# A change to a kernel

A Trainium2 kernel in Tile. Each change is traced through the code before it is run; then its result is given, and at the end why.

## The inputs

From the reference program:

~~~python
D_MODEL = 1024
BATCH = 1
SEQ = 1024
DEPTH = 1
N_META = 16
D_MIX = D_MODEL
D_ATTN = D_MIX // 2
D_CONV = D_MIX - D_ATTN
ATTN_HEADS = 4
HEAD_DIM = D_ATTN // (2 * ATTN_HEADS)
V_HEAD_DIM = 2 * HEAD_DIM
ROPE_DIM = HEAD_DIM // 4
ROPE_THETA = 500000.0
CONV_WIDTH = 31
D_FF = 4 * D_MODEL
Q_BLOCK = 128
EPS = 1e-6
N_Q_COLS = ATTN_HEADS * 2 * HEAD_DIM
N_K_COLS = ATTN_HEADS * 2 * HEAD_DIM
N_V_COLS = ATTN_HEADS * V_HEAD_DIM
N_C_COLS = 2 * D_CONV
D_IN = N_Q_COLS + N_K_COLS + N_V_COLS + N_C_COLS
kernel_name = "hymba_diffattn_conformer_hybrid"
_drawn_inputs = setup_inputs
def setup_inputs(seed: int = 0) -> dict:
    key = jax.random.key(seed)
    ks = jax.random.split(key, 20)
    f = jnp.float32
    n = lambda k, shape, s: (jax.random.normal(k, shape, f) * s).astype(f)
    return {
        "x": n(ks[0], (BATCH, SEQ, D_MODEL), 1.0),
        "meta_tokens": n(ks[1], (N_META, D_MODEL), 1.0),
        "norm1_gain": 1.0 + n(ks[2], (DEPTH, D_MODEL), 0.02),
        "w_in": n(ks[3], (DEPTH, D_MODEL, D_IN), D_MODEL ** -0.5),
        "q_norm_gain": 1.0 + n(ks[4], (DEPTH, HEAD_DIM), 0.02),
        "k_norm_gain": 1.0 + n(ks[5], (DEPTH, HEAD_DIM), 0.02),
        "lambda_q1": n(ks[6], (DEPTH, HEAD_DIM), 0.1),
        "lambda_k1": n(ks[7], (DEPTH, HEAD_DIM), 0.1),
        "lambda_q2": n(ks[8], (DEPTH, HEAD_DIM), 0.1),
        "lambda_k2": n(ks[9], (DEPTH, HEAD_DIM), 0.1),
        "subln_gain": 1.0 + n(ks[10], (DEPTH, V_HEAD_DIM), 0.02),
        "conv_w": n(ks[11], (DEPTH, CONV_WIDTH, D_CONV), CONV_WIDTH ** -0.5),
        "conv_b": n(ks[12], (DEPTH, D_CONV), 0.02),
        "conv_ln_gain": 1.0 + n(ks[13], (DEPTH, D_CONV), 0.02),
        "conv_ln_bias": n(ks[14], (DEPTH, D_CONV), 0.02),
        "w_out": n(ks[15], (DEPTH, D_MIX, D_MODEL), D_MIX ** -0.5),
        "norm2_gain": 1.0 + n(ks[16], (DEPTH, D_MODEL), 0.02),
        "w_up": n(ks[17], (DEPTH, D_MODEL, D_FF), D_MODEL ** -0.5),
        "w_down": n(ks[18], (DEPTH, D_FF, D_MODEL), D_FF ** -0.5),
    }
def setup_inputs(seed=0):
    import zlib
    import numpy as np
    out = dict(_drawn_inputs(seed))
    spreads = {}
    factors = {'norm1_gain': 2.851,
     'q_norm_gain': 6.126,
     'k_norm_gain': 5.251,
     'lambda_q1': 4.294,
     'lambda_k2': 8.0,
     'subln_gain': 5.054,
     'conv_b': 4.123,
     'conv_ln_gain': 6.486,
     'conv_ln_bias': 7.658,
     'norm2_gain': 3.51}
    for name, (base, spread) in spreads.items():
        noise = np.random.default_rng([zlib.crc32(name.encode()), seed]).standard_normal(out[name].shape)
        drawn = base * np.exp(spread * noise) if base else spread * noise
        out[name] = __import__('jax').numpy.asarray(drawn.astype(out[name].dtype))
    for name, factor in factors.items():
        out[name] = (out[name] * factor).astype(out[name].dtype)
    return out
~~~

## The kernel

This version passes the check below.

~~~python
import math
from contextlib import ExitStack
import concourse.bass as bass
import concourse.tile as tile
from concourse import mybir
from concourse.masks import make_identity
from concourse._compat import with_exitstack
F32 = mybir.dt.float32
F32R = mybir.dt.float32r
BF16 = mybir.dt.bfloat16
AF = mybir.ActivationFunctionType
ALU = mybir.AluOpType
AX = mybir.AxisListType
P = 128
D = 1024
NT = 8
NMETA = 16
NPOS = NMETA + NT * P
NH = 4
HD = 64
TAPS = 31
NF = 4096
EPS = 1e-6
NSLOT = 8
MASKED = -1e30
LATER = -200000
LOOK = 2
UQB = 3
FIN = 3
VPOS = 3
SPOS = (4, 6)
APOS = 1
CACT = [-5] * 4 + [-3] * 4
VBANK = "xsxxxxxxx"
C0 = 3
CS = 1.0
W0 = 18
AOUT = (19, 22, 23, 24, 28, 29, 30, 31)
KLAG = 1
KACT = False
YD = 4
LNA = (0, 1, 2, 3, 4, 5, 6, 7)
LNS = (0, 2)
CSP = 3
BLAG = 1
PRI = -150
WG = (True, True)
QG = False
WR = 2
@with_exitstack
def hybrid_layer_kernel(
    ctx: ExitStack,
    tc: tile.TileContext,
    x: bass.AP,
    meta: bass.AP,
    w_in: bass.AP,
    q_gain: bass.AP,
    k_gain: bass.AP,
    lams: bass.AP,
    cols: bass.AP,
    taps: bass.AP,
    rope: bass.AP,
    ngains: bass.AP,
    w_out: bass.AP,
    w_up: bass.AP,
    w_down: bass.AP,
    out: bass.AP,
):
    nc = tc.nc
    V, S, T, G = nc.vector, nc.scalar, nc.tensor, nc.gpsimd
    cp = ctx.enter_context(tc.tile_pool(name="cp", bufs=1))
    sp = ctx.enter_context(tc.tile_pool(name="sp", bufs=3))
    big = ctx.enter_context(tc.tile_pool(name="big", bufs=NSLOT))
    dr = ctx.enter_context(tc.tile_pool(name="dr", bufs=1, space=bass.MemoryType.DRAM))
    trp = ctx.enter_context(tc.tile_pool(name="trp", bufs=2, space=bass.MemoryType.PSUM))
    ps_a = tc.tile_pool(name="ps_a", bufs=6, space=bass.MemoryType.PSUM, reuse_waits="tile")
    pa = ps_a.__enter__()
    def slot(shape, dt, name):
        return big.tile(shape, dt, tag="slot", name=name)
    def tmp(shape, dt, name):
        return sp.tile(shape, dt, tag="tmp", name=name, bufs=4)
    def small(shape, name, bufs=2):
        return sp.tile(shape, F32, tag=name, name=name, bufs=bufs)
    def tr_bank(name):
        return trp.tile([P, 4, P], F32, tag="tr", name=name)
    RS = G
    warm = cp.tile([P, 1], F32, tag="warm", name="warm")
    G.memset(warm, 0.0)
    S.activation(warm, warm, AF.Exp)
    ident = cp.tile([P, P], F32, tag="ident", name="ident")
    make_identity(nc, ident)
    identb = cp.tile([P, P], BF16, tag="identb", name="identb")
    V.tensor_copy(identb, ident)
    maskb = cp.tile([P, P], BF16, tag="maskb", name="maskb")
    G.memset(maskb, 0.0)
    G.affine_select(out=maskb, in_=maskb, compare_op=ALU.is_ge, fill=MASKED, base=0,
                    pattern=[[-1, P]], channel_multiplier=1)
    mhalf = cp.tile([P, 8], F32, tag="mhalf", name="mhalf")
    G.memset(mhalf, -0.5)
    def rsqrt_of(dst, ss, eps):
        parts, n = ss.shape
        ms = small([P, 8], "ms", 4)[:parts, :n]
        RS.tensor_scalar(ms, ss, eps, None, ALU.add)
        G.tensor_tensor(out=dst, in0=ms, in1=mhalf[:parts, :n], op=ALU.pow)
    def split(hi, lo, src, eng=None):
        S.activation(hi, src, AF.Copy)
        (eng or V).tensor_tensor(out=lo, in0=src, in1=hi.bitcast(F32), op=ALU.subtract)
    def load_row(w, src, k, gain=None, eng=None):
        raw = sp.tile([P, 512], F32, tag="raw", name="raw", bufs=4)
        nc.sync.dma_start(raw, src[k * P:(k + 1) * P, :])
        if gain is None:
            split(w[:, 0, k, :], w[:, 1, k, :], raw, eng)
        else:
            g = gain[:, k:k + 1]
            S.activation(w[:, 0, k, :], raw, AF.Identity, scale=g)
            V.scalar_tensor_tensor(w[:, 1, k, :], raw, g, w[:, 0, k, :].bitcast(F32), ALU.mult, ALU.subtract)
    def load_half(src, name, gain=None, pool=None):
        w = (pool or wpool[0]).tile([P, 2, 4, 512], F32R, tag="slot", name=name)
        for k in range(4):
            load_row(w, src, k, gain)
        return w
    def load_in(g, pools=(None, None)):
        return [load_half(w_in[512 * hf:512 * hf + 512, 512 * g:512 * g + 512], f"w{g}{hf}",
                          gains[:, 0, 4 * hf:4 * hf + 4], pools[hf]) for hf in range(2)]
    wpool = [None]
    wp_a = tc.tile_pool(name="wp_a", bufs=2, reuse_waits="tile")
    wpool[0] = wp_a.__enter__()
    yt_pool = tc.tile_pool(name="yt_pool", bufs=1, side="right", reuse_waits="tile")
    ytp = yt_pool.__enter__()
    cv_pool = tc.tile_pool(name="cv_pool", bufs=1, side="right", reuse_waits="tile")
    cvp = cv_pool.__enter__()
    xm = cp.tile([P, 8, 48], F32R, tag="xm", name="xm")
    G.memset(xm.bitcast(F32), 0.0)
    mraw = slot([NMETA, D], F32, "mraw")
    nc.sync.dma_start(mraw, meta)
    xs = [slot([P, 4, D], F32, f"xs{g}") for g in range(2)]
    for t in range(2):
        nc.sync.dma_start(xs[0][:, t, :], x[t * P:(t + 1) * P, :])
    gains = cp.tile([P, 2, 8], F32, tag="gains", name="gains")
    nc.sync.dma_start(gains, ngains)
    xT = []
    for c in range(4):
        xT.append(slot([P, 2, 8, 260], F32R, f"xT{c}"))
    def xcol(t):
        return 4 + P * (t % 2)
    def norm_tile(src, parts, dst):
        ss = small([P, 1], "ss")
        junk = sp.tile([P, D], BF16, tag="tmp", name="junk", bufs=4)
        S.activation(junk[:parts, :], src, AF.Square, accum_out=ss[:parts])
        rs = small([P, 1], "rs")
        rsqrt_of(rs[:parts], ss[:parts], D * EPS)
        V.tensor_scalar(src, src, rs[:parts, 0:1], D ** 0.5, ALU.mult, ALU.mult)
        for hf in range(2):
            bank = tr_bank("xtr")
            for q in range(4):
                k = hf * 4 + q
                T.transpose(bank[:, q, :parts], src[:, k * P:(k + 1) * P], ident[:parts, :parts])
            dst(hf, bank)
    def meta_dst(hf, bank):
        ks = slice(4 * hf, 4 * hf + 4)
        split(xm[:, ks, 0:NMETA], xm[:, ks, 32:32 + NMETA], bank[:, :, :NMETA])
    norm_tile(mraw, NMETA, meta_dst)
    xmf = xm.bitcast(F32)
    for c in range(4):
        for part in range(2):
            o = 32 * part + 4 * c
            V.tensor_copy(xT[c][:, part, :, 0:4], xmf[:, :, o:o + 4])
    def x_tile(t):
        def tok_dst(hf, bank):
            c0 = xcol(t)
            split(xT[t // 2][:, 0, 4 * hf:4 * hf + 4, c0:c0 + P],
                  xT[t // 2][:, 1, 4 * hf:4 * hf + 4, c0:c0 + P], bank)
        norm_tile(xs[t // 4][:, t % 4, :], P, tok_dst)
    x_tile(0)
    x_tile(1)
    wu = [load_in(3)]
    for t in range(2, 8):
        nc.sync.dma_start(xs[t // 4][:, t % 4, :], x[t * P:(t + 1) * P, :])
    for t in range(2, 8):
        x_tile(t)
    cvec = cp.tile([P, 4, 4], F32, tag="cvec", name="cvec")
    nc.sync.dma_start(cvec, cols)
    cw = cvp.tile([P, 4, TAPS], F32, tag="cw", name="cw")
    nc.sync.dma_start(cw, taps)
    V.tensor_scalar(cw, cw, 0.5, None, ALU.mult)
    lnh = cp.tile([P, 2, 4], F32, tag="lnh", name="lnh")
    V.tensor_scalar(lnh[:, 0, :], cvec[:, :, 1], 0.5, None, ALU.mult)
    V.tensor_scalar(lnh[:, 1, :], cvec[:, :, 2], 0.5, None, ALU.mult)
    gsub = cp.tile([P, 1], F32, tag="gsub", name="gsub")
    V.tensor_scalar(gsub, cvec[:, 0, 3:4], (1.0 - 0.2) * P ** 0.5, None, ALU.mult)
    gq = tmp([P, HD], F32, "gq")
    gk = tmp([P, HD], F32, "gk")
    nc.sync.dma_start(gq, q_gain.partition_broadcast(P))
    nc.sync.dma_start(gk, k_gain.partition_broadcast(P))
    rtab = tmp([P, 9, 2, 8], F32, "rtab")
    nc.sync.dma_start(rtab, rope)
    tab_pool = tc.tile_pool(name="tab_pool", bufs=1, side="right", reuse_waits="tile")
    tbp = tab_pool.__enter__()
    qtab = tbp.tile([P, 9, 2, 16], F32, tag="qtab", name="qtab")
    ktab = tbp.tile([P, 9, 2, 16], F32, tag="ktab", name="ktab")
    for tab, g in ((qtab, gq), (ktab, gk)):
        for half in range(2):
            gh = g[:, 8 * half:8 * half + 8].unsqueeze(1).broadcast_to([P, 9, 8])
            V.tensor_tensor(out=tab[:, :, 0, 8 * half:8 * half + 8], in0=rtab[:, :, 0, :], in1=gh, op=ALU.mult)
            V.tensor_tensor(out=tab[:, :, 1, 8 * half:8 * half + 8], in0=rtab[:, :, 1, :], in1=gh, op=ALU.mult)
        V.tensor_scalar(tab[:, :, 1, 8:16], tab[:, :, 1, 8:16], -1.0, None, ALU.mult)
    V.tensor_scalar(qtab, qtab, HD ** 0.5, None, ALU.mult)
    gqk = cp.tile([P, HD], F32, tag="gqk", name="gqk")
    V.memset(gqk, 1.0)
    V.tensor_tensor(out=gqk[:, 16:], in0=gq[:, 16:], in1=gk[:, 16:], op=ALU.mult)
    V.tensor_scalar(gqk[:, 16:], gqk[:, 16:], HD ** 0.5, None, ALU.mult)
    lraw = tmp([P, 4, HD], F32, "lraw")
    nc.sync.dma_start(lraw, lams.partition_broadcast(P))
    lpr = tmp([P, 2, HD], F32, "lpr")
    V.tensor_tensor(out=lpr, in0=lraw[:, 0:2, :], in1=lraw[:, 2:4, :], op=ALU.mult)
    lsum = cp.tile([P, 2], F32, tag="lsum", name="lsum")
    V.tensor_reduce(lsum, lpr, axis=AX.X, op=ALU.add)
    lexp = cp.tile([P, 2], F32, tag="lexp", name="lexp")
    S.activation(lexp, lsum, AF.Exp)
    nlam = cp.tile([P, 1], F32, tag="nlam", name="nlam")
    V.tensor_tensor(out=nlam, in0=lexp[:, 1:2], in1=lexp[:, 0:1], op=ALU.subtract)
    V.tensor_scalar(nlam, nlam, -(0.8 - 0.6 * math.exp(-0.3 * 0)), None, ALU.add)
    NK = NPOS // 2
    KO = NMETA // 2
    csum = cvp.tile([P, 4, 15], F32, tag="csum", name="csum")
    V.tensor_tensor(out=csum, in0=cw[:, :, 30:1:-2], in1=cw[:, :, 29::-2], op=ALU.add)
    cb2 = cvp.tile([P, 4], F32, tag="cb2", name="cb2")
    V.tensor_scalar(cb2, cvec[:, :, 0], 2.0, None, ALU.mult)
    yt = ytp.tile([P, 4, NPOS], F32, tag="yt", name="yt")
    def fir(dst, src, k0, tap, n, bias, ka, kb):
        if bias is None:
            S.activation(dst[:, ka - k0:kb - k0], src[:, ka:kb], AF.Copy, scale=tap(0))
        else:
            S.activation(dst[:, ka - k0:kb - k0], src[:, ka:kb], AF.Identity, bias=bias, scale=tap(0))
        for d in range(1, n):
            lo = max(ka, d)
            o = dst[:, lo - k0:kb - k0]
            V.scalar_tensor_tensor(o, src[:, lo - d:kb - d], tap(d), o, ALU.mult, ALU.add)
    cab = {}
    def conv_taps(j, ka, kb, which):
        hb = yt[:, j, :].rearrange("p (s k) -> p s k", s=2)
        def even(d):
            return cw[:, j, TAPS - 1 - 2 * d:TAPS - 2 * d]
        def odd(d):
            return cw[:, j, TAPS - 2 - 2 * d:TAPS - 1 - 2 * d]
        def both(d):
            return csum[:, j, d:d + 1] if d < 15 else even(d)
        with tc.high_priority(offset=LATER):
            if ka == 0:
                cab[j] = [cvp.tile([P, NK - KO + o], F32, tag=n, name=n) for n, o in (("ca", 0), ("cb", 1), ("cc", 0))]
            ca, cb, cc = cab[j]
            if "a" in which:
                fir(ca, hb[:, 0, :], KO, even, 16, cvec[:, j, 0:1], max(ka, KO), kb)
            if "b" in which:
                fir(cb, hb[:, 1, :], KO - 1, odd, 15, None, max(ka, KO - 1), kb)
            if "c" in which:
                xs_ = cvp.tile([P, NK], F32, tag="cx", name="cx")
                V.tensor_tensor(out=xs_, in0=hb[:, 0, :], in1=hb[:, 1, :], op=ALU.add)
                fir(cc, xs_, KO, both, 16, cb2[:, j:j + 1], KO, NK)
                y = yt[:, j, 0:D].rearrange("p (k s) -> p k s", s=2)
                V.tensor_tensor(out=y[:, :, 0], in0=ca, in1=cb[:, 0:NK - KO], op=ALU.add)
                V.tensor_tensor(out=cc, in0=cc, in1=ca, op=ALU.subtract)
                V.tensor_tensor(out=y[:, :, 1], in0=cc, in1=cb[:, 1:], op=ALU.subtract)
    def three(ps, st, mv, first, last):
        T.matmul(ps, st[0], mv[0], start=first, stop=False)
        T.matmul(ps, st[0], mv[1], start=False, stop=False)
        T.matmul(ps, st[1], mv[0], start=False, stop=last)
    for jp in range(2):
        if jp == 0:
            wu.append(load_in(4, (big, big)))
            wk_ = load_in(1, (big, None))
        w = wu[jp]
        order = [(0, 0), (0, 1)] if jp == 0 else []
        order += [(c, jj) for jj in range(2) for c in range(4) if (c, jj) not in order]
        for c, jj in order:
            pu = []
            for ag in range(2):
                ps = pa.tile([P, 512], F32, tag="mm", name="pu")[:, :260]
                f0 = 256 * jj + P * ag
                for k in range(8):
                    wk = w[k // 4]
                    three(ps, (wk[:, 0, k % 4, f0:f0 + P], wk[:, 1, k % 4, f0:f0 + P]),
                          (xT[c][:, 0, k, :], xT[c][:, 1, k, :]), k == 0, k == 7)
                pu.append(ps)
            th = tmp([P, 260], F32, "th")
            S.activation(th, pu[1], AF.Tanh, scale=0.5)
            for n0, n1, k0 in ((4, 260, KO + P * c), (0, 4, 2 * c)):
                dst = yt[:, 2 * jp + jj, :].rearrange("p (s k) -> p k s", s=2)[:, k0:k0 + (n1 - n0) // 2, :]
                V.scalar_tensor_tensor(dst, th[:, n0:n1].rearrange("p (k s) -> p k s", s=2), 1.0,
                                       pu[0][:, n0:n1].rearrange("p (k s) -> p k s", s=2), ALU.add, ALU.mult)
            j = 2 * jp + jj
            if c == 3:
                conv_taps(j, 0, NK, "abc")
    def proj(w, t, bank=None):
        if bank is None:
            bank = pa.tile([P, 512], F32, tag="mm", name="pq")
        if t is None:
            for k in range(8):
                wk = w[k // 4]
                for part in range(2):
                    T.matmul(bank[:48, :], xm[:, k, :], wk[:, part, k % 4, :],
                             start=k == 0 and part == 0, stop=k == 7 and part == 1)
            both = tmp([P, 512], F32, "pm")[:NMETA, :]
            S.activation(both, bank[32:32 + NMETA, :], AF.Copy)
            V.tensor_tensor(out=both, in0=both, in1=bank[:NMETA, :], op=ALU.add)
            return both
        for k in range(8):
            c0 = xcol(t)
            st = (xT[t // 2][:, 0, k, c0:c0 + P], xT[t // 2][:, 1, k, c0:c0 + P])
            wk = w[k // 4]
            three(bank, st, (wk[:, 0, k % 4, :], wk[:, 1, k % 4, :]), k == 0, k == 7)
        return bank
    def sumsq(ps, n):
        ss = small([P, 8], "ss8")
        for g in range(8):
            junk = sp.tile([P, HD], BF16, tag="junk", name="junk3", bufs=2)
            S.activation(junk[:n], ps[:, g * HD:(g + 1) * HD], AF.Square, accum_out=ss[:n, g:g + 1])
        return ss
    def rope_inplace(v, tab, tt, n):
        m1 = tmp([P, 2, 8, 2, 8], F32, "rot")
        V.tensor_tensor(out=m1[:n].rearrange("p a g h d -> p a g (h d)"),
                        in0=v[:, :, 0:16].unsqueeze(1).broadcast_to([n, 2, 8, 16]),
                        in1=tab[:n, tt].unsqueeze(2).broadcast_to([n, 2, 8, 16]), op=ALU.mult)
        V.tensor_tensor(out=v[:, :, 0:16].rearrange("p g (h d) -> p g h d", h=2),
                        in0=m1[:n, 0], in1=m1[:n, 1, :, ::-1, :], op=ALU.add)
    kst = [slot([P, 4, NPOS], F32R, f"kst{hp}") for hp in range(2)]
    kpend = []
    kn_pool = tc.tile_pool(name="kn_pool", bufs=2, side="right", reuse_waits="tile")
    knp = kn_pool.__enter__()
    def k_front(tt):
        n = NMETA if tt == 0 else P
        ps = proj(wk_, None if tt == 0 else tt - 1)
        ss = sumsq(ps, n)
        rk = small([P, 8], "rk")
        rsqrt_of(rk[:n], ss[:n], HD * EPS)
        kn = knp.tile([P, 512], F32, tag="kn", name="kn", bufs=KLAG + 1)[:n]
        kv = kn.rearrange("p (g d) -> p g d", d=HD)
        if KACT:
            for g in range(8):
                S.activation(kv[:, g, :], ps[:, g * HD:(g + 1) * HD], AF.Identity, scale=rk[:n, g:g + 1])
        else:
            V.tensor_tensor(out=kv, in0=ps.rearrange("p (g d) -> p g d", d=HD),
                            in1=rk[:n].unsqueeze(2).broadcast_to([n, 8, HD]), op=ALU.mult)
        rope_inplace(kv, ktab, tt, n)
        return tt, kn
    def k_back(tt, kn):
        n = NMETA if tt == 0 else P
        c0 = 0 if tt == 0 else NMETA + P * (tt - 1)
        for hp in range(2):
            kt = knp.tile([P, 2, 4, HD], F32R, tag="kt", name="kt", bufs=2)[:n]
            src = kn.rearrange("p (a h c d) -> p a h c d", a=2, h=2, c=2)[:, hp]
            split(kt[:, :, 0::3, :], kt[:, :, 1:3, :], src)
            bank = tr_bank("ktr")
            ktf = kt.bitcast(F32).rearrange("p h b d -> p (h b d)")
            for q in range(4):
                T.transpose(bank[:, q, :n], ktf[:, q * P:(q + 1) * P], ident[:n, :n])
            S.activation(kst[hp][:, :, c0:c0 + n], bank[:, :, :n], AF.Copy)
    for tt in range(9 + KLAG):
        if tt < 9:
            kpend.append(k_front(tt))
        if tt >= KLAG:
            k_back(*kpend.pop(0))
    kn_pool.__exit__(None, None, None)
    wq_ = load_in(0, (None, big))
    qs = slot([P, NT, 512], F32, "qs")
    r8 = cp.tile([P, NT, 8], F32, tag="r8", name="r8")
    for t in range(NT):
        ps = proj(wq_, t)
        ss = sumsq(ps, P)
        rsqrt_of(r8[:, t, :], ss, HD * EPS)
        qv = qs[:, t, :].rearrange("p (g d) -> p g d", d=HD)
        V.tensor_tensor(out=qv, in0=ps.rearrange("p (g d) -> p g d", d=HD),
                        in1=gqk.unsqueeze(1).broadcast_to([P, 8, HD]), op=ALU.mult)
        V.tensor_tensor(out=qv[:, :, 0:1], in0=qv[:, :, 0:1], in1=qv[:, :, 0:1], op=ALU.max)
        rope_inplace(qv, qtab, t + 1, P)
    wv_ = load_in(2)
    vs, mc = [], []
    ps_a.__exit__(None, None, None)
    tab_pool.__exit__(None, None, None)
    cv_pool.__exit__(None, None, None)
    ps_b = tc.tile_pool(name="ps_b", bufs=2, space=bass.MemoryType.PSUM, reuse_waits="tile")
    pb = ps_b.__enter__()
    st_pool = tc.tile_pool(name="st_pool", bufs=1, side="right", reuse_waits="tile")
    stp = st_pool.__enter__()
    def xbank(name):
        return pb.tile([P, 4, P], F32, tag="x", name=name, bufs=2).rearrange("p a b -> p (a b)")
    def vbank(t):
        if VBANK[t] == "x":
            return xbank("pv")
        return pb.tile([P, 1024], F32, tag="s", name="pv")[:, :512]
    state = {}
    def conv_norm(t):
        cs = slice(t * P, (t + 1) * P)
        if t in LNS:
            bank = pb.tile([P, 8, P], F32, tag="s", name="ctrs")[:, 0:4, :]
        else:
            bank = tr_bank("ctr")
        for j in range(4):
            T.transpose(bank[:, j, :], yt[:, j, cs], ident)
        flat = bank.rearrange("p a b -> p (a b)")
        st6 = small([P, 6], "st6")
        V.bn_stats(st6, flat)
        mv = small([P, 2], "mv")
        V.bn_aggr(mv, st6)
        rs = small([P, 1], "rs")
        rsqrt_of(rs, mv[:, 1:2], EPS)
        if t in LNA:
            nm = small([P, 1], "nm")
            V.scalar_tensor_tensor(nm, mv[:, 0:1], -1.0, rs, ALU.mult, ALU.mult)
            S.activation(yt[:, :, cs], bank, AF.Identity, bias=nm[:, 0:1], scale=rs[:, 0:1])
        else:
            V.tensor_scalar(yt[:, :, cs], bank, mv[:, 0:1], rs[:, 0:1], ALU.subtract, ALU.mult)
    def conv_act(hf, j):
        if j == 0:
            mc.append(slot([P, 2, 4, 512], F32R, f"mc{hf}"))
        bank = tr_bank("ctr2")
        for q in range(4):
            t = 4 * hf + q
            T.transpose(bank[:, q, :], yt[:, j, t * P:(t + 1) * P], ident)
        flat = bank.rearrange("p a b -> p (a b)")
        y = tmp([P, 512], F32, "y")
        if j < YD:
            V.tensor_scalar(y, flat, lnh[:, 0, j:j + 1], lnh[:, 1, j:j + 1], ALU.mult, ALU.add)
        else:
            S.activation(y, flat, AF.Identity, bias=lnh[:, 1, j:j + 1], scale=lnh[:, 0, j:j + 1])
        th = tmp([P, 512], F32, "th2")
        S.activation(th, y, AF.Tanh)
        V.scalar_tensor_tensor(y, th, 1.0, y, ALU.add, ALU.mult)
        split(mc[hf][:, 0, j, :], mc[hf][:, 1, j, :], y)
    ma = [None, None]
    l0s = small([P, NT, NH], "l0s", bufs=1)
    def qstack(i, h, pool=None):
        qt = sp.tile([P, 384], F32R, tag="raw", name="qt", bufs=4)
        qsrc = qs[:, i, h * P:(h + 1) * P].rearrange("p (c d) -> p c d", c=2)
        qt_dup = qt[:, 0:256].rearrange("p (c b d) -> p c b d", c=2, b=2)
        qt_lo = qt[:, 256:384].rearrange("p (c d) -> p c d", c=2)
        S.activation(qt_dup, qsrc.unsqueeze(2).broadcast_to([P, 2, 2, HD]), AF.Copy)
        (G if QG else V).tensor_tensor(out=qt_lo, in0=qsrc, in1=qt_dup[:, :, 0, :].bitcast(F32), op=ALU.subtract)
        qtf = qt.bitcast(F32)
        bank = pb.tile([P, 4, P], F32, tag="x", name="qtr", bufs=2)
        for q in range(3):
            T.transpose(bank[:, q, :], qtf[:, q * P:(q + 1) * P], ident)
        uq = pool.tile([P, 3, P], F32R, tag=f"uq{h}", name=f"uq{h}") if pool else ap.tile([P, 3, P], F32R, tag="uq", name="uq", bufs=UQB)
        S.activation(uq, bank[:, 0:3, :], AF.Copy)
        return uq, bank
    def scores(i, h, uq, bank, pool=None):
        nkeys = NMETA + P * (i + 1)
        n = 4 * (7 - i) + h
        if n < 2:
            pt = pool.tile([P, 2, NPOS], F32, tag=f"pt{n}", name=f"pt{n}")
        elif n % 3 == 2:
            pt = ap.tile([P, 2, NPOS], F32, tag="pt", name="pt", bufs=1)
        else:
            pt = late_pools["pt"].tile([P, 2, NPOS], F32, tag="pt", name="pt", bufs=2)
        l1 = small([P, 1], "l1", 4)
        lead = NMETA if nkeys > 1024 else 0
        nmain = nkeys - lead
        def score(ps, c, k0, k1):
            kt = kst[h // 2][:, 2 * (h % 2) + c, :]
            rows = slice(64 * c, 64 * c + 64)
            diag = k1 == nkeys
            T.matmul(ps, uq[:, c, :], kt[:, k0:k1], start=True, stop=False)
            T.matmul(ps, uq[rows, 2, :], kt[rows, k0:k1], start=False, stop=not diag)
            if diag:
                T.matmul(ps[:, k1 - k0 - P:k1 - k0], identb, maskb, start=False, stop=True)
        for c in range(2):
            g = 2 * h + c
            lsum_ = l0s[:, i, h:h + 1] if c == 0 else l1
            if lead:
                msp = bank[:, 3, lead * c:lead * c + lead]
                score(msp, c, 0, lead)
                msb = small([P, NMETA], "msb", 4)
                V.tensor_copy(msb, msp)
                mxm = small([P, 1], "mxm", 4)
                V.tensor_reduce(mxm, msb, axis=AX.X, op=ALU.max)
            sps = pb.tile([P, 1024], F32, tag="s", name="sps")
            if nmain <= 512:
                base = 0
                score(sps[:, 0:nmain], c, lead, nkeys)
            else:
                hfw = nmain // 2
                base = 512 - hfw
                score(sps[:, base:512], c, lead, lead + hfw)
                score(sps[:, 512:512 + hfw], c, lead + hfw, nkeys)
            smain = sps[:, base:base + nmain]
            mx = small([P, 1], "mx", 4)
            bias = small([P, 1], "bias", 4)
            V.tensor_reduce(mx, smain, axis=AX.X, op=ALU.max)
            if lead:
                V.tensor_tensor(out=mx, in0=mx, in1=mxm, op=ALU.max)
            V.scalar_tensor_tensor(bias, mx, -1.0, r8[:, i, g:g + 1], ALU.mult, ALU.mult)
            S.activation(pt[:, c, lead:nkeys], smain, AF.Exp, bias=bias[:, 0:1], scale=r8[:, i, g:g + 1],
                         accum_out=lsum_)
            if lead:
                le = small([P, 1], "le")
                S.activation(pt[:, c, 0:lead], msb, AF.Exp, bias=bias[:, 0:1], scale=r8[:, i, g:g + 1],
                             accum_out=le)
                V.tensor_tensor(out=lsum_, in0=lsum_, in1=le, op=ALU.add)
        return pt, l1
    def mix(i, h, pt, l1):
        nkeys = NMETA + P * (i + 1)
        rc = small([P, 1], "rc")
        V.reciprocal(rc, l1)
        V.scalar_tensor_tensor(rc, l0s[:, i, h:h + 1], nlam[:, 0:1], rc, ALU.mult, ALU.mult)
        a = pt[:, 0, 0:nkeys]
        V.scalar_tensor_tensor(a, pt[:, 1, 0:nkeys], rc[:, 0:1], a, ALU.mult, ALU.add)
        u = ap.tile([P, 2, 9, P], F32R, tag="u", name="u")
        groups = [[0]] + [list(range(b, min(b + 4, i + 2))) for b in range(1, i + 2, 4)]
        for grp in groups:
            bank = tr_bank("atr")
            n = NMETA if grp[0] == 0 else P
            for q, b in enumerate(grp):
                k0 = NMETA + P * (b - 1) if b else 0
                T.transpose(bank[:n, q, :], a[:, k0:k0 + n], ident)
            b0, b1 = grp[0], grp[-1] + 1
            split(u[:n, 0, b0:b1, :], u[:n, 1, b0:b1, :], bank[:n, :b1 - b0, :])
        return u
    def values(i, h, u):
        if h == 0:
            state["osb"] = tmp([P, NH, P], F32, "osb")
            state["oss"] = small([P, NH], "oss")
        osb, oss = state["osb"], state["oss"]
        ops = pb.tile([P, 4, P], F32, tag="x", name="ops", bufs=2).rearrange("p a b -> p (a b)")[:, :256]
        for b in range(i + 2):
            n = P if b else NMETA
            vb = (vs[(b - 1) // 4][:, (b - 1) % 4] if b else vm)[:, h]
            T.matmul(ops, u[:n, 0, b, :], vb.rearrange("p a e -> p (a e)"), start=b == 0, stop=False)
            T.matmul(ops[:, 0:P], u[:n, 1, b, :], vb[:, 0, :], start=False, stop=b == i + 1)
        ob = ap.tile([P, P], F32, tag="ob", name="ob")
        S.activation(ob, ops[:, P:2 * P], AF.Copy)
        V.tensor_tensor(out=osb[:, h, :], in0=ops[:, 0:P], in1=ob, op=ALU.add)
        S.activation(ob, osb[:, h, :], AF.Square, accum_out=oss[:, h:h + 1])
    def finish(i, osb, oss):
        if i % 4 == 3:
            ma[i // 4] = (aux if i == 7 else big).tile([P, 2, NH, 512], F32R, tag="slot", name=f"ma{i // 4}")
        r0 = small([P, NH], "r0")
        V.reciprocal(r0, l0s[:, i, :])
        V.tensor_tensor(out=oss, in0=oss, in1=r0, op=ALU.mult)
        V.tensor_tensor(out=oss, in0=oss, in1=r0, op=ALU.mult)
        sr = small([P, NH], "sr")
        rsqrt_of(sr, oss, P * EPS)
        V.tensor_tensor(out=sr, in0=sr, in1=r0, op=ALU.mult)
        V.tensor_tensor(out=osb, in0=osb, in1=sr.unsqueeze(2).broadcast_to([P, NH, P]), op=ALU.mult)
        bank = tr_bank("otr")
        for h in range(NH):
            T.transpose(bank[:, h, :], osb[:, h, :], ident)
        mt = ma[i // 4]
        cs = slice((i % 4) * P, (i % 4) * P + P)
        S.activation(mt[:, 0, :, cs], bank, AF.Identity, scale=gsub[:, 0:1])
        V.scalar_tensor_tensor(mt[:, 1, :, cs], bank, gsub[:, 0:1], mt[:, 0, :, cs].bitcast(F32),
                               ALU.mult, ALU.subtract)
    def wout(e, nh, rows):
        if 0 in rows:
            pool = big
            state[e, nh] = pool.tile([P, 2, 4, 512], F32R, tag="slot", name=f"wo{e}{nh}")
        for k in rows:
            load_row(state[e, nh], w_out[512 * e:512 * e + 512, 512 * nh:512 * nh + 512], k,
                     eng=G if WG[e] else None)
    def half_out(pool, m, w, t):
        if pool is pb:
            ps = pb.tile([P, 4, P], F32, tag="x", name="po", bufs=2).rearrange("p a b -> p (a b)")
        else:
            ps = pool.tile([P, 512], F32, tag="mm", name="po")
        cs = slice((t % 4) * P, (t % 4) * P + P)
        src = m[t // 4]
        for e in range(4):
            three(ps, (src[:, 0, e, cs], src[:, 1, e, cs]), (w[:, 0, e, :], w[:, 1, e, :]), e == 0, e == 3)
        return ps
    cvo = {}
    def conv_out(t, nh):
        if t == NT - 1:
            wout(1, nh, range(4))
        ps = half_out(pb, mc, state[1, nh], t)
        xr = sp.tile([P, 512], F32, tag="raw", name="xr", bufs=4)
        nc.sync.dma_start(xr, x[t * P:(t + 1) * P, 512 * nh:512 * nh + 512])
        st = tmp([P, 512], F32, "cvo")
        V.tensor_tensor(out=st, in0=xr, in1=ps, op=ALU.add)
        cvo[t, nh] = dr.tile([P, 512], F32, tag=f"cvo{t}{nh}", name=f"cvo{t}{nh}")
        nc.sync.dma_start(cvo[t, nh], st)
    h2 = [None, None]
    def attn_out(pool, t, nh):
        if t % 4 == 3 and nh == 0:
            h2[t // 4] = big.tile([P, 4, D], F32, tag="slot", name=f"h2{t // 4}")
        hs = h2[t // 4][:, t % 4, 512 * nh:512 * nh + 512]
        nc.sync.dma_start(hs, cvo[t, nh])
        ps = half_out(pool, ma, state[0, nh], t)
        V.tensor_tensor(out=hs, in0=hs, in1=ps, op=ALU.add)
    uqs, pend = [], []
    for t in range(NT):
        ps = proj(wv_, t, vbank(t))
        if t % 4 == 0:
            vs.append(slot([P, 4, NH, 2, P], F32R, f"vs{t // 4}"))
        dst = vs[t // 4][:, t % 4]
        pv = ps.rearrange("p (h e) -> p h e", h=NH)
        split(dst[:, :, 0, :], dst[:, :, 1, :], pv)
        if t == VPOS:
            for tt in range(NT):
                conv_norm(tt)
        for h in range(2):
            if t == SPOS[h]:
                uqs.append(qstack(7, h, stp))
                pend.append(scores(7, h, *uqs.pop(0), stp))
        for k in range(8):
            if CACT[k] == t - 10:
                conv_act(k // 4, k % 4)
    psm = proj(wv_, None, vbank(NT))
    wp_a.__exit__(None, None, None)
    at_pool = tc.tile_pool(name="at_pool", bufs=2, reuse_waits="tile")
    ap = at_pool.__enter__()
    vm = ap.tile([NMETA, NH, 2, P], F32R, tag="vm", name="vm", bufs=1)
    split(vm[:, :, 0, :], vm[:, :, 1, :], psm.rearrange("p (h e) -> p h e", h=NH))
    units = [(i, h) for i in reversed(range(NT)) for h in range(NH)]
    fill_at = {}
    for k, (t, nh) in enumerate([(t, nh) for nh in range(2) for t in reversed(range(NT))]):
        fill_at.setdefault(C0 + int(k * CS), []).append((conv_out, t, nh))
    for k in range(8):
        fill_at.setdefault(W0 + k // WR, []).append((wout, 0, k // 4, [k % 4]))
    for k, n in enumerate(AOUT):
        fill_at.setdefault(n, []).append((attn_out, pb, 7 - k // 2, k % 2))
    mixed, done, aux = [], [], None
    late_pools = {}
    def ahead(n):
        for m in [n + LOOK + 1] if n else [2, 3]:
            if m < len(units):
                uqs.append(qstack(*units[m]))
        if n + LOOK < len(units):
            pend.append(scores(*units[n + LOOK], *uqs.pop(0)))
    for h in range(2):
        if SPOS[h] >= NT:
            uqs.append(qstack(7, h, stp))
            pend.append(scores(7, h, *uqs.pop(0), stp))
    for n in range(len(units) + BLAG):
        if n != 1:
            ahead(n)
        for k in range(8):
            if CACT[k] == n or n == 0 and -2 <= CACT[k] < 0:
                conv_act(k // 4, k % 4)
        if n < len(units):
            mixed.append(mix(*units[n], *pend.pop(0)))
        if n == 1:
            st_pool.__exit__(None, None, None)
            yt_pool.__exit__(None, None, None)
            aux = ctx.enter_context(tc.tile_pool(name="aux", bufs=1, side="right", reuse_waits="tile"))
            ap2 = tc.tile_pool(name="ap2", bufs=2, reuse_waits="tile")
            late_pools["pt"] = ap2.__enter__()
            ahead(1)
        if n >= BLAG:
            i, h = units[n - BLAG]
            values(i, h, mixed.pop(0))
            if h == NH - 1:
                done.append((n + FIN, i, state["osb"], state["oss"]))
            if done and (n >= done[0][0] or n - BLAG == len(units) - 1):
                finish(*done.pop(0)[1:])
        with tc.high_priority(offset=PRI):
            for f, *a in fill_at.get(n, []):
                f(*a)
    ap2.__exit__(None, None, None)
    at_pool.__exit__(None, None, None)
    ps_b.__exit__(None, None, None)
    wpool[0] = ctx.enter_context(tc.tile_pool(name="wp_b", bufs=3, reuse_waits="tile"))
    pcm = ctx.enter_context(tc.tile_pool(name="ps_c", bufs=6, space=bass.MemoryType.PSUM, reuse_waits="tile"))
    hn = [None, None]
    def norm2(t):
        hv = h2[t // 4][:, t % 4, :]
        cs = slice((t % 4) * P, (t % 4) * P + P)
        if t % 4 == 3:
            hn[t // 4] = [slot([P, 2, 4, 512], F32R, f"hn{t // 4}{kf}") for kf in range(2)]
        ss = small([P, 1], "ss")
        junk = sp.tile([P, D], BF16, tag="tmp", name="junk2", bufs=4)
        S.activation(junk, hv, AF.Square, accum_out=ss)
        rs = small([P, 1], "rs")
        rsqrt_of(rs, ss, D * EPS)
        for kf in range(2):
            xn = tmp([P, 512], F32, "xn")
            V.tensor_scalar(xn, hv[:, 512 * kf:512 * kf + 512], rs[:, 0:1], D ** 0.5, ALU.mult, ALU.mult)
            bank = tr_bank("htr")
            for q in range(4):
                T.transpose(bank[:, q, :], xn[:, q * P:(q + 1) * P], ident)
            dst = hn[t // 4][kf]
            split(dst[:, 0, :, cs], dst[:, 1, :, cs], bank)
    late = [(7 - k // 2, k % 2) for k in range(len(AOUT), 16)]
    for t in (7, 6, 5, 4):
        norm2(t)
        for _ in range(2):
            if late and t < 7:
                attn_out(pcm, *late.pop(0))
    for a in late:
        attn_out(pcm, *a)
    for t in (3, 2, 1, 0):
        norm2(t)
    NB = NF // 512
    def load_up(b):
        return [load_half(w_up[512 * hf:512 * hf + 512, 512 * b:512 * b + 512], f"wup{hf}",
                          gains[:, 1, 4 * hf:4 * hf + 4]) for hf in range(2)]
    def load_down(b):
        return [load_half(w_down[512 * b:512 * b + 512, 512 * nh:512 * nh + 512], f"wdn{nh}",
                          pool=big) for nh in range(2)]
    wup = load_up(0)
    wdn = load_down(0)
    for b in range(NB):
        at = [None, None]
        for c in (1, 0):
            dst = (wpool[0] if c else aux).tile([P, 2, 4, 512], F32R, tag="slot", name=f"at{c}")
            at[c] = dst
            for f in range(4):
                ps = pcm.tile([P, 512], F32, tag="mm", name="pf")
                for k in range(8):
                    w = wup[k // 4]
                    mv = hn[c][k // 4]
                    three(ps, (w[:, 0, k % 4, f * P:(f + 1) * P], w[:, 1, k % 4, f * P:(f + 1) * P]),
                          (mv[:, 0, k % 4, :], mv[:, 1, k % 4, :]), k == 0, k == 7)
                r = tmp([P, 512], F32, "r")
                S.activation(r, ps, AF.Relu)
                V.tensor_tensor(out=r, in0=r, in1=r, op=ALU.mult)
                split(dst[:, 0, f, :], dst[:, 1, f, :], r)
        if b + 1 < NB:
            wup = load_up(b + 1)
        nwdn = load_down(b + 1) if b + 1 < NB else None
        for t in reversed(range(NT)):
            hv = h2[t // 4][:, t % 4, :]
            src = at[t // 4]
            cs = slice((t % 4) * P, (t % 4) * P + P)
            for nh in range(2):
                ps = pcm.tile([P, 512], F32, tag="mm", name="pd")
                for f in range(4):
                    three(ps, (src[:, 0, f, cs], src[:, 1, f, cs]), (wdn[nh][:, 0, f, :], wdn[nh][:, 1, f, :]),
                          f == 0, f == 3)
                hs = hv[:, 512 * nh:512 * nh + 512]
                V.tensor_tensor(out=hs, in0=hs, in1=ps, op=ALU.add)
                if b == NB - 1:
                    nc.sync.dma_start(out[t * P:(t + 1) * P, 512 * nh:512 * nh + 512], hs)
        wdn = nwdn
def kernel(**inputs):
    import numpy as np
    import concourse.bacc as bacc
    from concourse.bass_utils import run_bass_kernel_spmd
    f = {k: np.asarray(v) for k, v in inputs.items()}
    w_in = f["w_in"][0]
    pos = np.arange(NPOS, dtype=np.float32)
    inv = np.float32(500000.0) ** (-np.arange(0, 16, 2, dtype=np.float32) / np.float32(16))
    ang = pos[:, None] * inv[None, :].astype(np.float32)
    tab = np.stack([np.cos(ang), np.sin(ang)], axis=1).astype(np.float32)
    rope = np.zeros((P, 9, 2, 8), np.float32)
    rope[:NMETA, 0] = tab[:NMETA]
    rope[:, 1:] = tab[NMETA:].reshape(NT, P, 2, 8).transpose(1, 0, 2, 3)
    wu = w_in[:, 1536:].reshape(D, 2, 4, P).transpose(0, 2, 1, 3).reshape(D, 1024)
    w_all = np.concatenate([w_in[:, :1536], wu], axis=1)
    ngains = np.stack([f["norm1_gain"][0].reshape(8, P).T, f["norm2_gain"][0].reshape(8, P).T], axis=1)
    cols = np.zeros((P, 4, 4), np.float32)
    for n, name in enumerate(("conv_b", "conv_ln_gain", "conv_ln_bias")):
        cols[:, :, n] = f[name][0].reshape(4, P).T
    cols[:, 0, 3] = f["subln_gain"][0]
    taps = f["conv_w"][0].reshape(TAPS, 4, P).transpose(2, 1, 0)
    arrs = [
        ("x", f["x"][0]),
        ("meta", f["meta_tokens"]),
        ("w_in", w_all),
        ("q_gain", f["q_norm_gain"][0]),
        ("k_gain", f["k_norm_gain"][0]),
        ("lams", np.stack([f["lambda_q1"][0], f["lambda_q2"][0], f["lambda_k1"][0], f["lambda_k2"][0]])),
        ("cols", cols),
        ("taps", taps),
        ("rope", rope),
        ("ngains", ngains),
        ("w_out", f["w_out"][0]),
        ("w_up", f["w_up"][0]),
        ("w_down", f["w_down"][0]),
    ]
    nc = bacc.Bacc("TRN2", target_bir_lowering=False, num_devices=1, dynamic_dma_scratch_size=512)
    arrays, args = {}, []
    for name, a in arrs:
        a = np.ascontiguousarray(a)
        arrays[f"in_{name}"] = a
        args.append(nc.dram_tensor(f"in_{name}", a.shape, mybir.dt.from_np(a.dtype), kind="ExternalInput").ap())
    args.append(nc.dram_tensor("out_0", (NT * P, D), F32, kind="ExternalOutput").ap())
    with tile.TileContext(nc, schedule_with_timeline_sim=True) as tc:
        hybrid_layer_kernel(tc, *args)
    r = run_bass_kernel_spmd(nc, [arrays], core_ids=[0])
    return r.results[0]["out_0"].reshape(1, NT * P, D)
~~~

## The check

Each version is built for the chip and then run in the instruction-level simulator with its race detector on. The run must end, and the outputs must be finite and agree with the reference within bounds. A version can fail by a data race, a semaphore race, a deadlock, NaN or inf, wrong values, a read of memory that it has not written, or a refusal by the build. The simulator fills memory that was never written with NaN and refuses most reads of bytes that still belong to an earlier tile. Tile gives a tile its slot at its first write; tiles of one tag take their slots in the order in which the code first writes them, while other ready work may be reordered; a deadlock over slots is found when the kernel is built. The race detector takes semaphore waits and drains, with what follows from them, as order. Queue order serves between TensorE's matmuls and transposes, except in the row-tile case below; on another engine it does not order a compute instruction's write after an earlier compute instruction's read, whatever the distance. It also counts as data races, when nothing orders them, two engines on one PSUM bank and 32-partition quadrant, reads included; two matmuls from different row tiles of one tiling mode into one bank and quadrant; and two Pool instructions in which different Q7 cores both read or both write the same 16 partitions, the cores being counted from each operand's start partition. A wait on an engine's compute instruction covers its earlier compute instructions. Most reads of SBUF or PSUM bytes last written under another tensor's name are refused, padding included.

## Change 1, to the kernel above

~~~diff
--- before.py
+++ after.py
@@ -27,18 +27,17 @@
 LOOK = 2
 UQB = 3
 FIN = 3
-VPOS = 3
+VPOS = (3, 4)
+APOSN = (3, 6)
 SPOS = (4, 6)
-APOS = 1
-CACT = [-5] * 4 + [-3] * 4
 VBANK = "xsxxxxxxx"
-C0 = 3
+C0 = 0
 CS = 1.0
 W0 = 18
 AOUT = (19, 22, 23, 24, 28, 29, 30, 31)
 KLAG = 1
 KACT = False
-YD = 4
+YD = (0, 4)
 LNA = (0, 1, 2, 3, 4, 5, 6, 7)
 LNS = (0, 2)
 CSP = 3
@@ -47,6 +46,12 @@
 WG = (True, True)
 QG = False
 WR = 2
+CORD = (0, 1, 2, 3, 4, 5, 6, 7)
+W1 = -1
+W1T = 4
+W11 = -1
+WR1 = 1
+W1P = 0
 @with_exitstack
 def hybrid_layer_kernel(
     ctx: ExitStack,
@@ -419,7 +424,7 @@
             T.transpose(bank[:, q, :], yt[:, j, t * P:(t + 1) * P], ident)
         flat = bank.rearrange("p a b -> p (a b)")
         y = tmp([P, 512], F32, "y")
-        if j < YD:
+        if j < YD[hf]:
             V.tensor_scalar(y, flat, lnh[:, 0, j:j + 1], lnh[:, 1, j:j + 1], ALU.mult, ALU.add)
         else:
             S.activation(y, flat, AF.Identity, bias=lnh[:, 1, j:j + 1], scale=lnh[:, 0, j:j + 1])
@@ -532,7 +537,7 @@
         S.activation(ob, osb[:, h, :], AF.Square, accum_out=oss[:, h:h + 1])
     def finish(i, osb, oss):
         if i % 4 == 3:
-            ma[i // 4] = (aux if i == 7 else big).tile([P, 2, NH, 512], F32R, tag="slot", name=f"ma{i // 4}")
+            ma[i // 4] = (aux if i == 7 and W11 < 0 else big).tile([P, 2, NH, 512], F32R, tag="slot", name=f"ma{i // 4}")
         r0 = small([P, NH], "r0")
         V.reciprocal(r0, l0s[:, i, :])
         V.tensor_tensor(out=oss, in0=oss, in1=r0, op=ALU.mult)
@@ -551,7 +556,7 @@
                                ALU.mult, ALU.subtract)
     def wout(e, nh, rows):
         if 0 in rows:
-            pool = big
+            pool = aux if e == 1 and nh == 1 and W11 >= 0 else big
             state[e, nh] = pool.tile([P, 2, 4, 512], F32R, tag="slot", name=f"wo{e}{nh}")
         for k in rows:
             load_row(state[e, nh], w_out[512 * e:512 * e + 512, 512 * nh:512 * nh + 512], k,
@@ -568,7 +573,7 @@
         return ps
     cvo = {}
     def conv_out(t, nh):
-        if t == NT - 1:
+        if t == CORD[0] and (1, nh) not in state:
             wout(1, nh, range(4))
         ps = half_out(pb, mc, state[1, nh], t)
         xr = sp.tile([P, 512], F32, tag="raw", name="xr", bufs=4)
@@ -593,16 +598,20 @@
         dst = vs[t // 4][:, t % 4]
         pv = ps.rearrange("p (h e) -> p h e", h=NH)
         split(dst[:, :, 0, :], dst[:, :, 1, :], pv)
-        if t == VPOS:
-            for tt in range(NT):
-                conv_norm(tt)
+        if t == W1T:
+            with tc.high_priority(offset=W1P):
+                wout(1, 0, range(4))
+        for hf in range(2):
+            if t == VPOS[hf]:
+                for tt in range(4 * hf, 4 * hf + 4):
+                    conv_norm(tt)
+            if t == APOSN[hf]:
+                for j in range(4):
+                    conv_act(hf, j)
         for h in range(2):
             if t == SPOS[h]:
                 uqs.append(qstack(7, h, stp))
                 pend.append(scores(7, h, *uqs.pop(0), stp))
-        for k in range(8):
-            if CACT[k] == t - 10:
-                conv_act(k // 4, k % 4)
     psm = proj(wv_, None, vbank(NT))
     wp_a.__exit__(None, None, None)
     at_pool = tc.tile_pool(name="at_pool", bufs=2, reuse_waits="tile")
@@ -611,8 +620,11 @@
     split(vm[:, :, 0, :], vm[:, :, 1, :], psm.rearrange("p (h e) -> p h e", h=NH))
     units = [(i, h) for i in reversed(range(NT)) for h in range(NH)]
     fill_at = {}
-    for k, (t, nh) in enumerate([(t, nh) for nh in range(2) for t in reversed(range(NT))]):
+    for k, (t, nh) in enumerate([(t, nh) for nh in range(2) for t in CORD]):
         fill_at.setdefault(C0 + int(k * CS), []).append((conv_out, t, nh))
+    if W11 >= 0:
+        for k in range(4):
+            fill_at.setdefault(W11 + k // WR1, []).insert(0, (wout, 1, 1, [k]))
     for k in range(8):
         fill_at.setdefault(W0 + k // WR, []).append((wout, 0, k // 4, [k % 4]))
     for k, n in enumerate(AOUT):
@@ -629,12 +641,20 @@
         if SPOS[h] >= NT:
             uqs.append(qstack(7, h, stp))
             pend.append(scores(7, h, *uqs.pop(0), stp))
-    for n in range(len(units) + BLAG):
+    for n in range(-1, len(units) + BLAG):
+        if n < 0:
+            with tc.high_priority(offset=PRI):
+                for f, *a in fill_at.get(n, []):
+                    f(*a)
+            continue
+        if n == W1:
+            with tc.high_priority(offset=W1P):
+                wout(1, 0, range(4))
         if n != 1:
             ahead(n)
-        for k in range(8):
-            if CACT[k] == n or n == 0 and -2 <= CACT[k] < 0:
-                conv_act(k // 4, k % 4)
+        if n == 0 and APOSN[1] >= NT:
+            for j in range(4):
+                conv_act(1, j)
         if n < len(units):
             mixed.append(mix(*units[n], *pend.pop(0)))
         if n == 1:
~~~

### Trace

1. The diff, hunk by hunk.
- Constants: `VPOS` becomes `(3, 4)`, `APOSN = (3, 6)` replaces `CACT` and `APOS`, `C0` goes from 3 to 0, `YD` becomes `(0, 4)`; `CORD`, `W1`, `W1T = 4`, `W11 = -1`, `WR1` and `W1P = 0` are new.
- `conv_act`: the test is `j < YD[hf]`, so half 0 computes `y` on ScalarE and half 1 on VectorE.
- `finish` and `wout`: pool choice depends on `W11`; at -1 both choices are unchanged (`aux` for i = 7, `big` for every wo tile).
- `conv_out`: `wout(1, nh, ...)` runs at t = `CORD[0]` = 0 only if the key is missing from `state`.
- V loop: `wout(1, 0, range(4))` at t = 4. `conv_norm` 0..3 and `conv_act(0, *)` run at t = 3, `conv_norm` 4..7 at t = 4, `conv_act(1, *)` at t = 6. Tags touched include big "slot", sp "raw", sp "tmp", trp "tr", pb "s".
- `fill_at`: order by `CORD`; the `W11` block is dead.
- Unit loop: starts at -1; the `W1` branch is dead; the `APOSN[1] >= NT` branch is dead.

2. Names. Does anything still read `CACT` or `APOS`? Both reading loops are removed and `APOS` had no reader. `YD[hf]` has hf 0 or 1. `state[1, 0]` is filled at t = 4, and `state[1, 1]` at the first nh = 1 conv_out (k = 8, n = 8). The n = -1 trip finds no entry and continues. No build error arises from names.

3. `conv_act(0, j)` at t = 3 reads `yt[:, j, 0:512]`. `conv_norm` 0..3 at t = 3 writes those columns for all j just before. The columns for tiles 4..7 are normalised at t = 4 and read at t = 6. Each conv_norm transposes its own columns of `yt` and rewrites only those, so neither half sees unnormalised data.

4. ScalarE form of `y`: `S.activation(y, flat, AF.Identity, bias=lnh[:, 1, j:j + 1], scale=lnh[:, 0, j:j + 1])` computes scale * in + bias, equal to the VectorE mult/add. The operands are [P, 1] columns, which the Trainium skill's ScalarE page allows. The values agree.

5. Slots of big's tag "slot", 8 in all, in first-write order: mraw, xs0, xs1, xT0..xT3, w40 fill the 8. w41 takes mraw's, wk0 takes xs0's, kst0 takes xs1's. After the jp = 1 projections w40 and w41 free: kst1 and wq1 take them. qs takes wk0's after K. vs0 takes wq1's after Q. Live at V, t = 0: xT0..xT3, kst0, kst1, qs, vs0 = 8. There is no spare.

6. Next claims, in the new code order: mc0 (t = 3), vs1 (t = 4, written by the split before `if t == W1T`), wo10 (t = 4), mc1 (t = 6). Releases: `proj(wv_, t)` reads `xT[t // 2]`, so xT0 frees after t = 1, xT1 after t = 3, xT2 after t = 5, xT3 after t = 7. kst, qs and vs0 live into the unit loop. mc0 gets xT0's slot and vs1 gets xT1's. Both releases come from earlier projections, so these close.

7. wo10 at t = 4 needs the third release, xT2's, whose last reader is proj(5), later in the code. Does proj(5) depend in any way on wo10 having its slot? By itself a late grant is harmless, since other ready work may go ahead. So the tags must be followed.

8. What `wout(1, 0, range(4))` holds while it waits. Each `load_row` does `raw = sp.tile([P, 512], F32, tag="raw", name="raw", bufs=4)`, a DMA into it, then `S.activation(hi, src, AF.Copy)` with hi = `w[:, 0, k, :]`, a part of wo10. For k = 0..3 that is four raw tiles, all 4 buffers of the tag. Each is released only after its reads, and those reads write wo10 (the `lo` subtraction on G does too). With wo10 slotless, all four raw buffers stay held. The earlier wv_ rows have drained into wp_a and do not help.

9. Next user of "raw": at t = 4, after the wout, `if t == SPOS[h]` with h = 0 calls `qstack(7, 0, stp)`. It takes `qt = sp.tile([P, 384], F32R, tag="raw", name="qt", bufs=4)`. This is the fifth tile, so its first write `S.activation(qt_dup, ...)` waits for a raw release, hence for wo10's slot.

10. `qstack` then takes `bank = pb.tile([P, 4, P], F32, tag="x", name="qtr", bufs=2)`, first written by `T.transpose(bank[:, q, :], qtf[...], ident)`, which reads qt. So qtr's first write waits too.

11. The t = 5 trip: `ps = proj(wv_, t, vbank(t))`. `VBANK = "xsxxxxxxx"` has "x" at index 5, so `vbank(5)` is `xbank("pv")`, tag "x". Tag x in code order: pv0, pv2, pv3, pv4, qtr, pv5. Tiles of one tag are first written in code order, so pv5 cannot be written before qtr even with the second x buffer free. Every matmul of proj(5) writes pv5.

12. The chain closes on itself: wo10's first write waits for xT2's release; that waits for proj(5); proj(5) writes pv5, behind qtr; qtr reads qt; qt waits for a raw buffer; the raw buffers wait for the splits into wo10. `high_priority(offset=W1P)` with offset 0 frees none of them, and no priority removes a slot wait.

13. kst0 and kst1 are read by scores of later units, qs by `qstack` of later units; vs0 by `values`; mc0 by `conv_out` at n >= 0; vs1 is filled through t = 7; xT3 is read at t = 6 and 7, behind pv5 in tag x. None can.

14. The same question for mc1 at t = 6, which needs xT3's slot, freed by proj(7). `conv_act(1, *)` may hold tmp buffers and both tr banks. `qstack(7, 1)` and `scores(7, 1)` use raw, x, s and small tags, not tmp or tr. So pv7 could still come after qtr. That place alone would not block; the raw tag makes the difference at t = 4.

15. Later places: conv_out at n = 0..15 reads mc0, mc1 and wo10, and wo11 at n = 8 follows wo10's last reader at n = 7. `cvo` tiles are DRAM with separate tags, read at n >= 19. No separate fault appears there.

16. Weighing: the cycle over big "slot", "raw" and "x" rests on fixed counts (8, 4) and on first-write order, so it holds on every schedule and is met while the kernel is built, before any simulation. No race or value fault comes earlier. The forecast is a deadlock over slots found by the build.

Verdict before the run: it deadlocks (chance of passing: 5 in 100).

### Result

The version deadlocked.

~~~text
DeadlockException: Deadlock detected!
Tile qt_2995 (needed by I-2996, InstActivation from kernel.py::442) is waiting for a slot of tag 'raw' of pool 'sp' (bufs=4); all of that tag's slots are held by raw_2915, raw_2919, raw_2923, raw_2927.
Tile wo10_2914 (needed by I-2917, InstActivation from kernel.py::111) is waiting for a slot of tag 'slot' of pool 'big' (bufs=8); all of that tag's slots are held by kst0_1562, kst1_1563, mc0_2837, qs_2218, vs0_2689, vs1_2911, xT2_110, xT3_111.
Tile th2_3146 (needed by I-3147, InstActivation from kernel.py::432) is waiting for a slot of tag 'tmp' of pool 'sp' (bufs=4); all of that tag's slots are held by y_3108, y_3120, y_3132, y_3144.
If the tiles on a line above must be live at the same time, raise bufs= for their tag or give some of them another tag.
  line 796, in kernel: with tile.TileContext(nc, schedule_with_timeline_sim=True) as tc:
~~~

## Trying a fix

Steps 7 to 12 found this fault: `wo10_2914` waits while `xT2_110` and `xT3_111` are live, the four `raw` tiles 2915 to 2927 wait on it, and `qt_2995` waits on them. A repair must put the wo10 load behind the code of `proj(5)`; `W1T = 5` is the first such trip.

~~~diff
--- before.py
+++ after.py
@@ -49,5 +49,5 @@
 CORD = (0, 1, 2, 3, 4, 5, 6, 7)
 W1 = -1
-W1T = 4
+W1T = 5
 W11 = -1
 WR1 = 1
~~~

At t = 4 `qt` finds drained raw buffers, so qtr, pv5 and all of proj(5) go ahead and xT2's slot reaches wo10. The raw rows then drain before the qt of t = 6. The risk is mc1, which holds four y tiles in tmp until proj(7) frees xT3; proj(7), qstack and scores need neither tmp nor tr, so this closes. Big still holds eight, and wo11 at n = 8 follows wo10's last reader. Chance of passing: 88 in 100.

The patched version passed the check.

The run confirms that the moved load lets the build order every first write; the patched version was not run on a chip. The patch cures the fault for the check and gives up one trip of the load's head start. "A repair must put the wo10 load behind the code of `proj(5)`" is too strong: by the code, a fifth "raw" buffer or a separate tag for `qt` would also break the cycle, though neither was built and the space for it was not tested.

## Why change 1 failed

A tile gets its slot only after the last reader of the slot's earlier tile, and tiles of one tag are first written in code order, so that reader must not stand behind anything that the waiting load holds. The earlier kernel ran `wout` inside `conv_out`, after all projections, which protected it. The th2 line is a consequence: three y tiles wait for mc1, which stands behind wo10, and the fourth for th2.

On a chip. The build stops while the instructions are being ordered, so no program exists and nothing reaches a chip.

The trace in hindsight. The trace's forecast was right, and steps 7 to 12 decided it. The message confirms the slot and raw holders; it does not name the tag "x" link, which comes from the code.

Step 5 is false in its order: "mraw, xs0, xs1, xT0..xT3, w40". xs1 is first written by the DMA loop after `x_tile(1)`, while xT0..xT3 are first written before it, so the order is mraw, xs0, xT0..xT3, xs1, w40. The eight live slots at V are unaffected.

Step 14 saw that `conv_act(1, *)` may hold tmp buffers; the message shows all four held by y tiles. Its "both tr banks" does not hold: each bank is last read by the instruction that writes its y, and all four y tiles got a buffer, so no tr bank stays held there. Its claim that this place alone would not block agrees with the patched version, which keeps `APOSN = (3, 6)` and passed.

To carry over. When a weight load is moved earlier in a kernel with full tags, find the last reader of the tile whose slot it will take; if that reader comes later in the code, follow every staging buffer the load holds, and the tags of the work queued behind it, to see whether that reader can still start.
